# Phase A and B token order moved to chunk-offset-major, with a simpler u reshuffle through DRAM and some stores moved to another DMA queue

A Trainium2 kernel in Tile, reviewed for correctness before it was run.

## The reference

~~~python
import math
import jax, jax.numpy as jnp
from jax import lax
import numpy as np
D_MODEL = 2048
BATCH = 1
SEQ = 512
DEPTH = 2
N_A_LAYERS = DEPTH // 2
N_B_LAYERS = DEPTH - N_A_LAYERS
S5_WIDTH = D_MODEL
S5_GROUP = 16
S5_GROUPS = S5_WIDTH // S5_GROUP
S5_STATE = 64
DT_MIN = 1e-3
DT_MAX = 1e-1
FOX_HEAD_DIM = 128
FOX_HEADS = D_MODEL // FOX_HEAD_DIM
FOX_WIDTH = FOX_HEADS * FOX_HEAD_DIM
Q_BLOCK = 128
RMS_EPS = 1e-6
NEG_INF = -1e30
kernel_name = "yoco_s5_fox_hybrid"
F32 = jnp.float32
def rmsnorm(x, g):
    xf = x.astype(F32)
    y = xf * lax.rsqrt(jnp.mean(xf * xf, axis=-1, keepdims=True) + RMS_EPS)
    return (y * g.astype(F32)).astype(x.dtype)
def s5_ssm(u, a_re, a_im, log_dt, b_re, b_im, c_re, c_im, d_skip):
    bsz, seq, _ = u.shape
    uf = u.astype(F32).reshape(bsz, seq, S5_GROUPS, S5_GROUP)
    dt = jnp.exp(log_dt.astype(F32))[:, None]
    ar = a_re.astype(F32)
    ai = a_im.astype(F32)
    mag = jnp.exp(ar * dt)
    abar_re = mag * jnp.cos(ai * dt)
    abar_im = mag * jnp.sin(ai * dt)
    den = ar * ar + ai * ai
    nr = abar_re - 1.0
    coef_re = (nr * ar + abar_im * ai) / den
    coef_im = (abar_im * ar - nr * ai) / den
    bu_re = jnp.einsum('bsgc,gpc->bsgp', uf, b_re.astype(F32))
    bu_im = jnp.einsum('bsgc,gpc->bsgp', uf, b_im.astype(F32))
    x_re = coef_re * bu_re - coef_im * bu_im
    x_im = coef_re * bu_im + coef_im * bu_re
    shape_a = (1, seq, S5_GROUPS, S5_STATE)
    a_seq_re = jnp.broadcast_to(abar_re, shape_a)
    a_seq_im = jnp.broadcast_to(abar_im, shape_a)
    def combine(left, right):
        a1r, a1i, b1r, b1i = left
        a2r, a2i, b2r, b2i = right
        return (a2r * a1r - a2i * a1i,
                a2r * a1i + a2i * a1r,
                a2r * b1r - a2i * b1i + b2r,
                a2r * b1i + a2i * b1r + b2i)
    _, _, h_re, h_im = lax.associative_scan(combine, (a_seq_re, a_seq_im, x_re, x_im), axis=1)
    y = (jnp.einsum('bsgp,gcp->bsgc', h_re, c_re.astype(F32))
         - jnp.einsum('bsgp,gcp->bsgc', h_im, c_im.astype(F32)))
    y = y + d_skip.astype(F32).reshape(S5_GROUPS, S5_GROUP) * uf
    return y.reshape(bsz, seq, S5_WIDTH)
def s5_layer(h, g_pre, g_post, w_in, a_re, a_im, log_dt, b_re, b_im, c_re, c_im, d_skip, w_glu, b_glu, w_out):
    xn = rmsnorm(h, g_pre)
    uz = xn @ w_in
    u, z = jnp.split(uz, 2, axis=-1)
    y = s5_ssm(u, a_re, a_im, log_dt, b_re, b_im, c_re, c_im, d_skip)
    y = jax.nn.gelu(y)
    y = y * jax.nn.sigmoid(y @ w_glu.astype(F32) + b_glu.astype(F32))
    y = y.astype(h.dtype) * jax.nn.silu(z)
    return h + rmsnorm(y @ w_out, g_post)
def shared_kv(h, g_kv, w_kv, b_f):
    bsz, seq, _ = h.shape
    kvf = rmsnorm(h, g_kv) @ w_kv
    k = kvf[..., :FOX_WIDTH]
    v = kvf[..., FOX_WIDTH:2 * FOX_WIDTH]
    f_logit = kvf[..., 2 * FOX_WIDTH:]
    k = k.reshape(bsz, seq, FOX_HEADS, FOX_HEAD_DIM).transpose(0, 2, 1, 3)
    v = v.reshape(bsz, seq, FOX_HEADS, FOX_HEAD_DIM).transpose(0, 2, 1, 3)
    log_f = jax.nn.log_sigmoid(f_logit.astype(F32) + b_f.astype(F32))
    cum = jnp.cumsum(log_f, axis=1).transpose(0, 2, 1)
    return k, v, cum
def fox_attention(q, k, v, cum):
    bsz, nh, seq, dh = q.shape
    nblk = seq // Q_BLOCK
    qb = q.reshape(bsz, nh, nblk, Q_BLOCK, dh).transpose(2, 0, 1, 3, 4)
    cb = cum.reshape(bsz, nh, nblk, Q_BLOCK).transpose(2, 0, 1, 3)
    kpos = jnp.arange(seq)
    scale = dh ** -0.5
    def block(args):
        q_i, c_i, i = args
        s = jnp.einsum('bhqd,bhkd->bhqk', q_i, k, preferred_element_type=F32) * scale
        s = s + c_i[..., :, None] - cum[:, :, None, :]
        qpos = i * Q_BLOCK + jnp.arange(Q_BLOCK)
        s = jnp.where(kpos[None, :] <= qpos[:, None], s, NEG_INF)
        p = jax.nn.softmax(s, axis=-1)
        return jnp.einsum('bhqk,bhkd->bhqd', p.astype(v.dtype), v)
    o = lax.map(block, (qb, cb, jnp.arange(nblk)))
    return o.transpose(1, 2, 0, 3, 4).reshape(bsz, nh, seq, dh)
def fox_layer(h, g_pre, g_post, w_in, w_out, k, v, cum):
    bsz, seq, _ = h.shape
    qz = rmsnorm(h, g_pre) @ w_in
    q, z = jnp.split(qz, 2, axis=-1)
    q = q.reshape(bsz, seq, FOX_HEADS, FOX_HEAD_DIM).transpose(0, 2, 1, 3)
    o = fox_attention(q, k, v, cum)
    o = o.transpose(0, 2, 1, 3).reshape(bsz, seq, FOX_WIDTH)
    o = o.astype(h.dtype) * jax.nn.silu(z)
    return h + rmsnorm(o @ w_out, g_post)
def setup_inputs(seed: int = 0) -> dict:
    key = jax.random.key(seed)
    ks = jax.random.split(key, 24)
    nrm = lambda k, shp, s: jax.random.normal(k, shp, F32) * s
    n = jnp.arange(S5_STATE, dtype=F32)
    a_re = -0.5 + nrm(ks[4], (N_A_LAYERS, S5_GROUPS, S5_STATE), 0.01)
    a_im = math.pi * n + nrm(ks[5], (N_A_LAYERS, S5_GROUPS, S5_STATE), 0.01)
    log_dt = jax.random.uniform(ks[6], (N_A_LAYERS, S5_GROUPS), F32, math.log(DT_MIN), math.log(DT_MAX))
    return {
        "x": nrm(ks[0], (BATCH, SEQ, D_MODEL), 1.0),
        "norm_pre": 1.0 + nrm(ks[1], (DEPTH, D_MODEL), 0.02),
        "norm_post": 1.0 + nrm(ks[2], (DEPTH, D_MODEL), 0.02),
        "s5_w_in": nrm(ks[3], (N_A_LAYERS, D_MODEL, 2 * S5_WIDTH), D_MODEL ** -0.5),
        "s5_a_re": a_re,
        "s5_a_im": a_im,
        "s5_log_dt": log_dt,
        "s5_b_re": nrm(ks[7], (N_A_LAYERS, S5_GROUPS, S5_STATE, S5_GROUP), (2 * S5_GROUP) ** -0.5),
        "s5_b_im": nrm(ks[8], (N_A_LAYERS, S5_GROUPS, S5_STATE, S5_GROUP), (2 * S5_GROUP) ** -0.5),
        "s5_c_re": nrm(ks[9], (N_A_LAYERS, S5_GROUPS, S5_GROUP, S5_STATE), S5_STATE ** -0.5),
        "s5_c_im": nrm(ks[10], (N_A_LAYERS, S5_GROUPS, S5_GROUP, S5_STATE), S5_STATE ** -0.5),
        "s5_d": nrm(ks[11], (N_A_LAYERS, S5_WIDTH), 1.0),
        "s5_w_glu": nrm(ks[12], (N_A_LAYERS, S5_WIDTH, S5_WIDTH), S5_WIDTH ** -0.5),
        "s5_b_glu": nrm(ks[13], (N_A_LAYERS, S5_WIDTH), 0.01),
        "s5_w_out": nrm(ks[14], (N_A_LAYERS, S5_WIDTH, D_MODEL), S5_WIDTH ** -0.5),
        "kv_norm": 1.0 + nrm(ks[15], (D_MODEL,), 0.02),
        "kv_w": nrm(ks[16], (D_MODEL, 2 * FOX_WIDTH + FOX_HEADS), D_MODEL ** -0.5),
        "kv_b_f": jax.random.uniform(ks[17], (FOX_HEADS,), F32, 2.0, 7.0),
        "fox_w_in": nrm(ks[18], (N_B_LAYERS, D_MODEL, 2 * FOX_WIDTH), D_MODEL ** -0.5),
        "fox_w_out": nrm(ks[19], (N_B_LAYERS, FOX_WIDTH, D_MODEL), FOX_WIDTH ** -0.5),
    }
def reference(x, norm_pre, norm_post, s5_w_in, s5_a_re, s5_a_im, s5_log_dt, s5_b_re, s5_b_im,
              s5_c_re, s5_c_im, s5_d, s5_w_glu, s5_b_glu, s5_w_out, kv_norm, kv_w, kv_b_f,
              fox_w_in, fox_w_out):
    h = x
    k = v = cum = None
    for layer in range(DEPTH):
        if layer < N_A_LAYERS:
            i = layer
            h = s5_layer(h, norm_pre[layer], norm_post[layer], s5_w_in[i], s5_a_re[i], s5_a_im[i],
                         s5_log_dt[i], s5_b_re[i], s5_b_im[i], s5_c_re[i], s5_c_im[i], s5_d[i],
                         s5_w_glu[i], s5_b_glu[i], s5_w_out[i])
        else:
            if layer == N_A_LAYERS:
                k, v, cum = shared_kv(h, kv_norm, kv_w, kv_b_f)
            j = layer - N_A_LAYERS
            h = fox_layer(h, norm_pre[layer], norm_post[layer], fox_w_in[j], fox_w_out[j], k, v, cum)
    return h
_drawn_inputs = setup_inputs
def setup_inputs(seed=0):
    import zlib
    import numpy as np
    out = dict(_drawn_inputs(seed))
    spreads = {}
    factors = {'s5_a_re': 8.0, 's5_b_glu': 8.0, 'kv_norm': 3.721}
    for name, (base, spread) in spreads.items():
        noise = np.random.default_rng([zlib.crc32(name.encode()), seed]).standard_normal(out[name].shape)
        drawn = base * np.exp(spread * noise) if base else spread * noise
        out[name] = __import__('jax').numpy.asarray(drawn.astype(out[name].dtype))
    for name, factor in factors.items():
        out[name] = (out[name] * factor).astype(out[name].dtype)
    return out
~~~

## The kernel before

This version passed the check below.

Parts that the change does not touch are left out, as marked.

~~~python
import math
from contextlib import ExitStack
import numpy as np
import concourse.bass as bass
import concourse.bacc as bacc
import concourse.tile as tile
from concourse import mybir
from concourse.bass_utils import run_bass_kernel_spmd
F32 = mybir.dt.float32
F32R = mybir.dt.float32r
I32 = mybir.dt.int32
AF = mybir.ActivationFunctionType
ALU = mybir.AluOpType
AX = mybir.AxisListType
PSUM = bass.MemoryType.PSUM
DRAM = bass.MemoryType.DRAM
P = 128
S = 512
NQ = 4
CL = 8
NC = S // CL
EPS = 1e-6
MAGIC = 12582912.0
# ... lines 24 to 38 left out
EXP_C = [1.0, 0.5, 1.0 / 6, 1.0 / 24, 1.0 / 120, 1.0 / 720, 1.0 / 5040]
SIN_C = _series(_f_sin, 0.0, (math.pi / 2) ** 2 * 1.01, 6)
COS_C = _series(_f_cos, 0.0, (math.pi / 2) ** 2 * 1.01, 6)
ATH_C = _series(_f_atanh, 0.0, 1.0 / 9, 7)
# ... lines 43 to 47 left out
class Kern:
# ... lines 49 to 102 left out
    def bank(self, tag="b", name="bank"):
        return self.pp.tile([P, S], F32, tag=tag, name=name, bufs=(3 if tag == "proj" else 5))
    def piece(self, src, scale=None, pool=None, urgent=True, eng=None):
# ... lines 106 to 108 left out
        with self.tc.high_priority() if urgent else ExitStack():
            raw = self.wp.tile(shp, F32, tag="wraw", name="wraw", bufs=4)
# ... lines 111 to 113 left out
            hi = wp.tile(shp, F32R, tag=f"whi{n}", name="whi", bufs=2)
            lo = wp.tile(shp, F32R, tag=f"wlo{n}", name="wlo", bufs=2)
            self.act(hi, raw)
            (eng if eng and scale is None else nc.vector).tensor_tensor(lo, raw, hi, op=ALU.subtract)
        return hi, lo
    def stream(self, items, urgent=True):
        self.items, self.ready = list(items), []
        self.ahead(urgent)
    def ahead(self, urgent=True):
        if self.items and len(self.ready) < 1:
            key, w, scale, *eng = self.items.pop(0)
# ... lines 125 to 129 left out
    def mm3(self, ps, hi, lo, xh, xl, k):
        mm = self.nc.tensor.matmul
        mm(ps, lhsT=hi, rhs=xh, start=(k == 0), stop=False)
        mm(ps, lhsT=lo, rhs=xh, start=False, stop=False)
        mm(ps, lhsT=hi, rhs=xl, start=False, stop=(k == self.K - 1))
    def proj(self, key, xh, xl, parts=None):
        nc, K = self.nc, self.K
# ... lines 137 to 149 left out
    def values(self, key, xh, xl, nproj):
# ... lines 151 to 153 left out
        w = pcs[0][0].shape[-1]
        ps = [self.bank("proj" if b < nproj else "b", "v")[:, :w] for b in range(S // P)]
        hk = K // len(pcs)
        for k in range(K):
            hi, lo = (v[:, k % hk, :] for v in pcs[k // hk])
            for b, o in enumerate(ps):
                bs = slice(b * P, (b + 1) * P)
                nc.tensor.matmul(o, lhsT=xh[k][:, bs], rhs=hi, start=(k == 0), stop=False)
                nc.tensor.matmul(o, lhsT=xh[k][:, bs], rhs=lo, start=False, stop=False)
                nc.tensor.matmul(o, lhsT=xl[k][:, bs], rhs=hi, start=False, stop=(k == K - 1))
        self.ahead()
        return ps
    def tok_stage(self, w, g, xh, xl, slot, done, then=None):
        nc, K, D = self.nc, self.K, self.D
        nb = S // P
        gb = self.tp.tile([P, D], F32, tag="gb", name="gb")
        nc.sync.dma_start(gb, bass.AP(g.tensor, g.offset, [[0, P], [1, D]]))
        W = min(S, D)
        nch = D // W
        parts = [(c, 0, W) for c in range(nch - 1)] + [(nch - 1, 0, W // 2), (nch - 1, W // 2, W // 2)]
        ss = [self.cp.tile([P, 1, len(parts)], F32, tag=f"ss{b}", name="ss", bufs=2) for b in range(nb)]
# ... lines 175 to 178 left out
        def mm(ps, b, k, hi, lo):
            bs = slice(b * P, (b + 1) * P)
            nc.tensor.matmul(ps, lhsT=xh[k][:, bs], rhs=hi, start=(k == 0), stop=False)
            nc.tensor.matmul(ps, lhsT=xh[k][:, bs], rhs=lo, start=False, stop=False)
            nc.tensor.matmul(ps, lhsT=xl[k][:, bs], rhs=hi, start=False, stop=(k == K - 1))
        def evac(n, b, ps):
            c, f0, fw = parts[n]
            o = og[c, b][:, f0:f0 + fw]
            junk = self.tp.tile([P, fw], F32, tag="junk", name="junk", bufs=2)
# ... lines 188 to 190 left out
        for n, (c, f0, fw) in enumerate(parts):
            kk = min(K, 1024 // fw)
            src = lambda k: w[c, :, k:k + kk, f0:f0 + fw]
            if n < last:
                tags = ["b"] * 4 if n % 2 == 0 else ["proj"] * 3 + ["b"]
                ps = [self.bank(tags[b], f"tok{b}")[:, :fw] for b in range(nb)]
                for k in range(0, K, kk):
# ... lines 198 to 201 left out
                for b in range(nb):
                    evac(n, b, ps[b])
            else:
                pcs = [self.piece(src(k), pool=None if x > 1 else (self.tp, "2"))
                       for x, k in enumerate(range(0, K, kk))]
                for b in range(nb):
# ... lines 208 to 218 left out
    def rsqrt(self, ss, scale, out_scale=1.0):
        nb = ss.shape[1]
        m = self.cp.tile([P, 4, nb], F32, tag=f"rs_m{nb}", name="rs_m", bufs=2)
# ... lines 222 to 227 left out
        self.ts(x, src, scale * f, ALU.mult, EPS * f, ALU.add)
        self.ts(y.bitcast(I32), x.bitcast(I32), 1, ALU.logical_shift_right)
        self.ts(y.bitcast(I32), y.bitcast(I32), -1.0, ALU.mult, float(0x5F3759DF - 0x400000 + 0x40000000), ALU.add)
        for _ in range(3):
            if nb == 1:
                self.ts(a, y, y, ALU.mult, x, ALU.mult)
                self.ts(y, a, 1.5, ALU.add, y, ALU.mult)
            else:
                self.tt(a, y, y, ALU.mult)
                self.tt(a, a, x, ALU.mult)
                self.stt(y, a, 1.5, y, ALU.add, ALU.mult)
        return y
    def rows(self, r, out, pool, tag):
        nc = self.nc
        nb = S // P
        rb = pool.tile([P, nb, P], F32, tag=tag, name="rs_b", bufs=2 if tag == "ev" else 1)
        with self.tc.high_priority():
            nc.vector.tensor_copy(rb, r.unsqueeze(2).to_broadcast([P, nb, P]))
        ps = self.bank(name="rows")
        for b in range(nb):
            nc.tensor.matmul(ps[:, b * P:(b + 1) * P], lhsT=rb[:, b, :], rhs=self.ident, start=True, stop=True)
        self.act(out, ps)
    def ssm_params(self, i):
        nc, NG = self.nc, self.NG
        sp = self.sp
        A, E, R, CO = self.AP, self.E, self.R, self.CO
        s1 = sp.tile([P, 16, NG], F32, tag="Bt", name="scr1")
        s2 = sp.tile([P, 17, NG], F32, tag="tmp", name="scr2")
        s3 = sp.tile([P, 15, NG], F32, tag="BT", name="scr3")
        ar, ai, ld, dt, x, t, n, r, q, mag, den, nr = (s1[:, k, :] for k in range(12))
        th3, cs3, sn3 = (s2[:, k:k + 3] for k in (8, 11, 14))
        nc.scalar.dma_start(s1[:, 0:3, :], i["ssm_a"])
        self.exp_acc(dt, ld, t, n, r, q)
        self.tt(x, ar, dt, ALU.mult)
# ... lines 262 to 304 left out
        w3, w4 = (s3[:, x:x + 6].rearrange("p a g -> p (a g)").rearrange("p (g l b) -> p g l b", l=2, b=3)
                  for x in (2, 8))
        e = lambda b: (c[:, :, :, b], si[:, :, :, b])
        self.csq_unit(*e(2), *e(1), g)
        self.csq_unit(*e(4), *e(2), g)
# ... lines 310 to 313 left out
    def ssm_group(self, i, q0, nq):
        nc, sp = self.nc, self.sp
        bc = [P, nq, 32]
        B4 = self.B4 = sp.tile([P, nq, 3, 16], F32, tag="B4", name="B4")
        Ca = sp.tile([P, nq, 16, 2], F32, tag="Ca", name="Ca")
        Cb = sp.tile([P, nq, 16, 2], F32, tag="Cb", name="Cb")
        self.C4 = [v.rearrange("p q c s -> p q (c s)") for v in (Ca, Cb)]
        braw = sp.tile([P, nq, 3, 16], F32, tag="braw", name="braw")
        nc.sync.dma_start(braw[:, :, 1:3], i["ssm_b"][:, q0:q0 + nq])
        nc.sync.dma_start(Ca, i["ssm_c"][:, q0:q0 + nq])
        self.act(braw[:, :, 0], braw[:, :, 2], scale=-1.0)
        co = lambda c: self.CO[:, c, q0:q0 + nq].unsqueeze(2).to_broadcast(bc)
        two = lambda v, s: v[:, :, s:s + 2].rearrange("p q s c -> p q (s c)")
        t = sp.tile(bc, F32, tag="tmp", name="gt")
        self.tt(two(B4, 1), two(braw, 1), co(0), ALU.mult)
# ... lines 329 to 333 left out
    def ssm_tables(self, i, j):
# ... lines 335 to 339 left out
        T = {}
        Bt = sp.tile([P, NQ, 2, 16, CL], F32, tag="Bt", name="Bt")
        bv = Bt.rearrange("p q s c t -> p q (s c) t")
        bc = [P, NQ, 32, CL]
        pw = lambda c: self.AP[:, c, qs, 0:CL].unsqueeze(2).to_broadcast(bc)
        vv = lambda s: self.B4[:, ql:ql + NQ, s:s + 2].rearrange("p q s c -> p q (s c)").unsqueeze(3).to_broadcast(bc)
        t = sp.tile(bc, F32, tag="tmp", name="btt")
        self.tt(bv, pw(0), vv(1), ALU.mult)
        self.tt(t, pw(1), vv(0), ALU.mult)
        self.tt(bv, bv, t, ALU.add)
        BT = T["BT"] = sp.tile([P, NQ, 2, P], F32, tag="BT", name="BT")
# ... lines 351 to 356 left out
        rot = T["rot"] = sp.tile([P, NQ, 3, NC], F32, tag="rot", name="rot")
        rv = rot[:, :, 1:3].rearrange("p q s (a b) -> p q (s a) b", b=8)
        bc = [P, NQ, 16, 8]
        e8 = lambda s: self.E[:, qs, 1, s:s + 2].rearrange("p q s a -> p q (s a)").unsqueeze(3).to_broadcast(bc)
        e1 = lambda s: self.E[:, qs, 0, 1 + s].unsqueeze(2).to_broadcast(bc)
        t = sp.tile(bc, F32, tag="tmp", name="rt")
        self.tt(rv, e8(1), e1(0), ALU.mult)
# ... lines 364 to 366 left out
        dec = T["dec"] = self.dec[j % 2]
        self.act(dec[:, :, :, 1:], self.R[:, qs].unsqueeze(2).unsqueeze(3).to_broadcast([P, NQ, 2, NC - 1]))
        return T
    def ssm_kernel(self, j, T):
# ... lines 371 to 373 left out
        Et = T["E"] = sp.tile([P, NQ, CL + 1, 16, 2], F32, tag="Et", name="Et", bufs=2)
        ev = Et.rearrange("p q t c s -> p q t (c s)")
        bc = [P, NQ, CL + 1, 32]
        pe = lambda c: self.AP[:, c, qs, :].unsqueeze(3).to_broadcast(bc)
        ve = lambda s: self.C4[s][:, ql:ql + NQ].unsqueeze(2).to_broadcast(bc)
        t = sp.tile(bc, F32, tag="tmp", name="ett")
        self.tt(ev, pe(0), ve(0), ALU.mult)
# ... lines 381 to 387 left out
        for q in range(NQ):
            for c in range(2):
                nc.tensor.matmul(kps[32 * q:32 * q + 32, :], lhsT=bb[:, q, c].rearrange("p g c -> p (g c)"),
                                 rhs=Et[:, q, 0:CL, :, c].rearrange("p t c -> p (t c)"),
                                 start=(c == 0), stop=(c == 1))
        kt = self.ktp[j % 2]
        self.stt(kt[:, 112:P], self.eye16, self.vec["d"][:, j:j + 1], kps[:, :16], ALU.mult, ALU.add)
        self.act(kt[:, P:240], kps[:, 16:])
        kd = self.dp.tile([8, 16, 240], F32, tag="kd", name="kd", bufs=2)
        nc.sync.dma_start(kd.rearrange("g c n -> (g c) n"), kt)
        M = T["M"] = sp.tile([P, 8, P], F32, tag="M", name="M", bufs=2)
        for g in range(8):
            s = kd[g]
            nc.sync.dma_start(M[:, g, :], bass.AP(s.tensor, s.offset, [[240, 16], [16, 8], [1, P]]))
    def ssm_u(self, j, ps):
        nc, sp = self.nc, self.sp
        u = sp.tile([P, CL, NC], F32, tag="u", name="u", bufs=2)
        self.tt(u.rearrange("p t k -> p k t"), ps.rearrange("p (k t) -> p k t", t=CL),
                self.rstd.rearrange("p (k t) -> p k t", t=CL), ALU.mult)
        ub = self.dp.tile([16, CL, 8, NC], F32, tag="ub", name="ub", bufs=2)
        for t in range(CL):
            nc.sync.dma_start(ub[:, CL - 1 - t].rearrange("c g k -> g c k"), u[:, t, :])
        U = sp.tile([P, 8, NC], F32, tag="U", name="U", bufs=3)
        nc.sync.dma_start(U, ub.rearrange("c t g k -> (c t) g k"))
        return U
    def ssm_scan(self, j, U, T):
        nc, sp = self.nc, self.sp
        X = self.bank(name="xps").rearrange("p (q c k) -> p q c k", q=NQ, c=2)
        for q in range(NQ):
            for c in range(2):
                for g in range(2):
                    pg = slice(64 * g, 64 * g + 64)
                    nc.tensor.matmul(X[pg, q, c], lhsT=T["BT"][:, q, c, pg], rhs=U[:, 2 * q + g, :],
                                     start=True, stop=True)
        rot = T["rot"]
        bc = [P, NQ, 2, NC]
        c_ = rot[:, :, 1:2].to_broadcast(bc)
        t = sp.tile(bc, F32, tag="rt2", name="zt")
        Z = sp.tile(bc, F32, tag="Z", name="Z")
# ... lines 427 to 429 left out
        G = sp.tile(bc, F32, tag="X", name="G")
        fl = lambda v: v.rearrange("p q c k -> p (q c k)")
        nc.vector.tensor_tensor_scan(fl(G), fl(T["dec"]), fl(Z), 0.0, op0=ALU.mult, op1=ALU.add)
        t = sp.tile(bc, F32, tag="rt2", name="ht")
        W = sp.tile(bc, F32, tag="Z", name="hw")
        self.tt(t, rot[:, :, ::2], G[:, :, ::-1], ALU.mult)
        self.tt(W, G, c_, ALU.mult)
        for h in range(2):
            ph = slice(64 * h, 64 * h + 64)
            self.tt(self.Hbd[ph, :, :, h, 1:], W[ph, :, :, :NC - 1], t[ph, :, :, :NC - 1], ALU.add)
    def ssm_y(self, j, U, T):
        nc, sp = self.nc, self.sp
        yps = self.bank(name="yps").rearrange("p (g k) -> p g k", k=NC)
        H, Et, M = self.Hbd, T["E"], T["M"]
        for q in range(NQ):
            o = yps[:, 2 * q:2 * q + 2, :].rearrange("p g k -> p (g k)")
            for c in range(2):
                nc.tensor.matmul(o, lhsT=Et[:, q, 1:CL + 1, :, c].rearrange("p t c -> p (t c)"),
                                 rhs=H[:, q, c].rearrange("p g k -> p (g k)"), start=(q == c == 0), stop=False)
        for g in range(2 * NQ):
            for h in range(2):
                ph = slice(64 * h, 64 * h + 64)
                nc.tensor.matmul(yps[ph, g, :], lhsT=M[:, g, ph], rhs=U[:, g, :],
                                 start=False, stop=(g == 2 * NQ - 1))
        g_ = sp.tile([P, 8, NC], F32, tag="gy", name="gy", bufs=2)
        self.act(g_, yps, AF.Gelu_apprx_tanh)
        for g in range(8):
            nc.sync.dma_start(self.y_d[j][g].rearrange("c t k -> t c k"), g_[:, g, :])
    def silu2(self, out, z):
        self.act(out, z, AF.Tanh, scale=0.5)
        self.stt(out, out, 1.0, z, ALU.add, ALU.mult)
    def setup(self, i):
        nc, K, tc = self.nc, self.K, self.tc
        op = lambda name, **kw: self.ctx.enter_context(tc.tile_pool(name=name, bufs=1, **kw))
        cp = self.cp = op("const")
        self.wp = op("w")
        self.ap_ = op("acts")
        self.dp = op("dram", space=DRAM)
        self.pp = op("psum", space=PSUM)
        names = ["pre0", "pre1", "kv", "d", "b"]
        vecs = cp.tile([P, len(names), K], F32, name="vecs")
        nc.sync.dma_start(vecs, i["vecs"])
        self.ident = cp.tile([P, P], F32, name="ident")
        nc.gpsimd.dma_start(self.ident, i["c_ident"])
        self.eye16 = cp.tile([P, 16], F32, name="eye16")
        nc.gpsimd.dma_start(self.eye16, i["c_eye16"])
        self.vec = {n: vecs[:, x, :] for x, n in enumerate(names)}
        self.rstd = cp.tile([P, S], F32, name="rstd")
        self.y_d = [self.dp.tile([8, 16, CL, NC], F32, name=f"y_d{k}") for k in range(K)]
        self.z_d = [self.dp.tile([P, S], F32, name=f"z_d{k}") for k in range(K)]
        self.h_d = [self.dp.tile([P, K * P], F32, name=f"h_d{b}") for b in range(S // P)]
    def act_tile(self, which, k, dt=F32R):
        return self.ap_.tile([P, S], dt, tag=f"{which}{k}", name=f"{which}{k}")
    def load(self, src, name):
        t = self.tp.tile([P, S], F32, tag="ld", name=name, bufs=3)
        self.nc.sync.dma_start(t, src)
        return t
    def order_a(self):
        K = self.K
# ... lines 489 to 513 left out
    def phase_a(self, i):
        nc, K, D, tc = self.nc, self.K, self.D, self.tc
        self.NG = NQ * K
        with ExitStack() as ctx:
            sp = self.sp = ctx.enter_context(tc.tile_pool(name="ssm", bufs=1))
            self.AP = sp.tile([P, 2, self.NG, CL + 1], F32, name="apow")
            self.E = sp.tile([P, self.NG, 2, 3, 8], F32, name="phasors")
            self.R = sp.tile([P, self.NG], F32, name="rdec")
            self.CO = sp.tile([P, 3, self.NG], F32, name="coef")
            seq = self.order_a()
            ws = [((c, j), i["w_in"][j + (K if c == "z" else 0)], None) for c, j in seq if c in "uz"]
            xin = [("ga", 1), ("gt", 1), ("X", 1), ("Z", 1), ("rt2", 1), ("gy", 2), ("gy", 2),
                   ("u", 2), ("u", 2), ("U", 3), ("U", 3), ("U", 3), ("rot", 1), ("braw", 1),
                   ("zt", 2), ("zt", 2)]
            assert K <= len(xin)
            zero = sp.tile([P, S], F32, tag="BT", name="zero")
            nc.vector.memset(zero, 0.0)
            warm = self.bank(name="warm")
            for _ in range(5):
                nc.tensor.matmul(warm, lhsT=zero[:, :P], rhs=zero, start=True, stop=True)
            self.dec = [sp.tile([P, NQ, 2, NC], F32, name=f"dec{b}") for b in range(2)]
            self.bb = [sp.tile([P, NQ, 2, 2, 16], F32, name=f"bb{b}") for b in range(2)]
            self.ktp = [sp.tile([P, 240], F32, name=f"ktp{b}") for b in range(2)]
            self.Hbd = sp.tile([P, NQ, 2, 2, NC], F32, name="hbd")
# ... lines 538 to 543 left out
            def w_part(n, k0):
                if k0 % hk == 0:
                    shp = [P, hk, P]
                    raw = self.wp.tile(shp, F32, tag="wraw", name="wraw", bufs=4)
                    p2, th, tl, b = (self.wp, "whi", "wlo", 2) if k0 == 0 else (sp, "M", "Et", 2)
                    hl[n] = (raw, p2.tile(shp, F32R, tag=th, name="whi", bufs=b),
                             p2.tile(shp, F32R, tag=tl, name="wlo", bufs=b))
                    two[n].append(hl[n][1:])
                r, h, l = (v[:, k0 % hk:k0 % hk + q4] for v in hl[n])
                nc.sync.dma_start(r, ws[n][1][:, k0:k0 + q4, :])
                self.act(h, r)
                self.tt(l, r, h, ALU.subtract)
            def x_part(k):
                tg, nb_ = xin[k]
                x = sp.tile([P, S], F32, tag=tg, name="xin", bufs=nb_)
                nc.sync.dma_start(x, i["xT"][k])
                h, l = self.act_tile("ah", k), self.act_tile("al", k)
                g = self.vec["pre0"][:, k:k + 1]
# ... lines 562 to 565 left out
            for k in range(0, K, q4):
# ... lines 567 to 570 left out
                for k_ in range(k + 2, k + q4):
                    x_part(k_)
            self.weng = nc.sync
            self.stream(ws[2:], urgent=False)
            nb, W = S // P, min(S, D)
            nch = D // W
            ssx = self.cp.tile([P, nb, nch], F32, name="ssx")
            for b in range(nb):
                for c in range(nch):
                    tg, nb_ = xin[nch * b + c]
                    x = sp.tile([P, W], F32, tag=tg, name="xtok", bufs=nb_)
                    nc.sync.dma_start(x, i["x"][b * P:(b + 1) * P, c * W:(c + 1) * W])
                    self.act(x, x, AF.Square, accum_out=ssx[:, b, c:c + 1])
            self.weng = nc.gpsimd
            first = [self.bank("proj", "proj") for _ in range(2)]
            for k in range(K):
# ... lines 587 to 589 left out
            T, U = {}, {}
            for n, (c, j) in enumerate(seq):
                if n < 2:
                    ps = first[n]
                elif c in "zu":
                    ps = self.proj((c, j), xh, xl)
                if seq[n + 1:n + 2] == [("u", 0)]:
                    with tc.high_priority():
                        rstd = self.rsqrt(ssx, 1.0 / D)
                if (c, j) == ("z", K - 1):
                    self.z_last = ps
                elif c == "z":
                    z = sp.tile([P, S], F32, tag="zt", name="zt", bufs=2)
                    self.act(z, ps)
                    (nc.sync if n < 2 else nc.scalar).dma_start(self.z_d[j], z)
                elif c == "u":
                    if j == 0:
                        self.rows(rstd, self.rstd, sp, "gt")
                    U[j] = self.ssm_u(j, ps)
                elif c == "tab":
                    T[j] = self.ssm_tables(i, j)
                elif c == "ker":
                    self.ssm_kernel(j, T[j])
                elif c == "scan":
                    self.ssm_scan(j, U[j], T[j])
                elif c == "y":
                    self.ssm_y(j, U[j], T[j])
                if n == 0:
                    self.ssm_params(i)
    def load_y(self, i, pool):
        nc, K = self.nc, self.K
        yh, yl, pcs = [], [], []
        ys = [pool.tile([P, S], F32, name=f"yld{k}") for k in range(K)]
        for k, y in enumerate(ys):
            nc.sync.dma_start(y, self.y_flat(k))
        hk = min(8, K)
        for k, y in enumerate(ys):
            if k % hk == 0:
                pcs.append(self.piece(i["w_glu"][0][:, k:k + hk, :], urgent=False))
            h, l = self.act_tile("ah", k), self.act_tile("al", k)
            self.split(y, h, l)
            yh.append(h)
            yl.append(l)
            if k == hk - 1:
                z = pool.tile([P, S], F32, name="z_last")
                self.act(z, self.z_last)
                nc.scalar.dma_start(self.z_d[K - 1], z)
        self.stream([(("g", f), i["w_glu"][f], None) for f in range(1, K)])
        self.ready.insert(0, (("g", 0), pcs))
        return yh, yl
    def y_flat(self, k):
        return self.y_d[k].rearrange("g c t k -> (g c) (t k)")
    def phase_b(self, i, yh, yl):
        nc, K, tp = self.nc, self.K, self.tp
        nat = lambda v: v.rearrange("p (k t) -> p t k", t=CL)
        tk = lambda v: v.rearrange("p (t k) -> p t k", t=CL)
        hb = self.cp.tile([P, K], F32, name="hb")
        self.ts(hb, self.vec["b"], 0.5, ALU.mult)
        for f in range(K):
            z = self.load(self.z_d[f], "zld")
            y = self.load(self.y_flat(f), "yld2")
            t1 = tp.tile([P, S], F32, tag="t1", name="gth", bufs=2)
            self.tt(z, z, self.rstd, ALU.mult)
            self.act(t1, z, AF.Tanh, scale=0.5)
            self.stt(z, t1, 1.0, z, ALU.add, ALU.mult)
            self.tt(tk(y), nat(z), tk(y), ALU.mult)
            ps = self.proj(("g", f), yh, yl)
            th = tp.tile([P, S], F32, tag="t1", name="gth", bufs=2)
            self.act(th, ps, AF.Tanh, scale=0.5, bias=hb[:, f:f + 1])
            self.stt(th, th, 1.0, y, ALU.add, ALU.mult)
            self.split(tk(th), nat(self.BH[:, f]), nat(self.BL[:, f]))
    def phase_c(self, i):
        nc, K, D, tp = self.nc, self.K, self.D, self.tp
        BH, BL = self.BH, self.BL
        nb = S // P
        W = min(S, D)
        nch, nf = D // W, W // P
        xs = {}
        for b in range(nb):
            for c in range(nch):
                x = xs[c, b] = self.act_tile("ah", nb * c + b, F32)[:, :W]
                nc.sync.dma_start(x, i["x"][b * P:(b + 1) * P, c * W:(c + 1) * W])
        ss2 = self.cp.tile([P, nb, nch], F32, tag="ss", name="ss2", bufs=2)
        hs = {}
        def done(b, og, ss):
# ... lines 675 to 679 left out
            for c in range(nch):
                nc.sync.dma_start(self.h_d[b][:, c * W:(c + 1) * W], og[c])
        def then(b):
            for c in range(nch):
                ps = self.bank("b" if c % 2 else "proj", "hT")[:, :W].rearrange("p (f t) -> p f t", t=P)
                for f in range(nf):
                    nc.tensor.transpose(ps[:, f], hs[c, b][:, f * P:(f + 1) * P], self.ident)
                o = (slice(None), slice(c * nf, (c + 1) * nf), slice(b * P, (b + 1) * P))
                self.split(ps, BH[o], BL[o])
        slot = lambda n: self.act_tile("al", n, F32)[:, :W]
        self.tok_stage(i["w_out"], i["g_post0"], self.bh, self.bl, slot, done, then)
        items = self.items_d(i)
        self.stream([w + (nc.gpsimd,) for w in items])
        t2 = (nb - 2) * P
        self.ps0 = self.proj(("k", 0), self.bh, self.bl,
                             [(0, t2, None), (t2, S, lambda: (then(nb - 2), then(nb - 1)))])
        for b in range(nb):
            for c in range(nch):
                junk = tp.tile([P, W], F32, tag="junk", name="junk", bufs=2)
                self.act(junk, hs[c, b], AF.Square, accum_out=ss2[:, b, c:c + 1])
        self.rcol = self.rsqrt(ss2, 1.0 / D)
    def v_groups(self):
        K = self.K
        out, h = [], 0
        while h < K:
            n = min(2 if h == 0 else S // P, K - h)
            out.append((h, n))
            h += n
        return out
    def order_d(self):
        K = self.K
        out, late = [], False
        vs = [h for h, _ in self.v_groups()]
        for h in range(K):
            if h == 0:
                steps, late = "kvqzs", True
            elif h == K - 1:
                steps = "qtkoszo" if late else "qkoszo"
            elif h in vs:
                steps, late = ("kt" if late else "k") + "qovszt", False
            else:
                steps, late = ("ktqozs" if late else "koqzs"), True
            out += [(c, h) for c in steps]
        return out
    def items_d(self, i):
        K = self.K
        kv, g1 = self.vec["kv"], self.vec["pre1"]
        src = {"k": lambda h: (i["kv_k"][h], kv), "q": lambda h: (i["w_fox"][h], g1),
               "v": lambda h: (i[f"kv_v{h}"], kv), "z": lambda h: (i["w_fox"][K + h], g1)}
        return [((c, h),) + src[c](h) for c, h in self.order_d() if c in src]
    def forget(self, i, ps):
# ... lines 731 to 734 left out
        tri, ones, bf = cons[:, :P], cons[:, P:2 * P], cons[:, 2 * P:2 * P + 16]
        nc.sync.dma_start(cons[:, :2 * P], i["c_tri"])
        self.mask = cp.tile([P, P], F32, name="mask")
        nc.gpsimd.dma_start(self.mask, i["c_mask"])
        nc.sync.dma_start(bf, bass.AP(i["b_f"].tensor, i["b_f"].offset, [[0, P], [1, 16]]))
        tmp = self.act_tile("ah", K - 1, F32).rearrange("p (n b h) -> p n b h", b=nb, h=16)
        v, a, t, n, r, q, e, lf = (tmp[:, x] for x in range(8))
# ... lines 742 to 755 left out
    def cumulate(self, tri, ones, lf, row):
# ... lines 757 to 759 left out
        cps = self.bank(name="cum")[:, :16 * nb].rearrange("p (b h) -> p b h", h=16)
        nc.tensor.matmul(cps, lhsT=tri, rhs=lf, start=True, stop=False)
        for b in range(nb - 1):
            nc.tensor.matmul(cps[:, b + 1:], lhsT=ones, rhs=lf[:, b:b + 1].to_broadcast([P, nb - 1 - b, 16]),
                             start=False, stop=(b == nb - 2))
        self.cq = cp.tile(shp, F32, name="cq")
# ... lines 766 to 770 left out
        self.c_d = self.dp.tile([16, S], F32, name="c_d")
        nc.sync.dma_start(self.c_d, row)
    def gates(self, h):
# ... lines 774 to 776 left out
        B = ap.tile([P, nb, P], F32, tag="ck", name="ck")
        nc.sync.dma_start(B.rearrange("p b k -> p (b k)"), bass.AP(src.tensor, src.offset, [[0, P], [1, S]]))
        Bm = ap.tile([P, nb, P], F32, tag="ckm", name="ckm")
        nc.gpsimd.tensor_tensor(Bm, B, self.mask.unsqueeze(1).to_broadcast([P, nb, P]), op=ALU.add)
        return B.rearrange("p b k -> p (b k)"), Bm
    def scores(self, h, kh, kl, qh, ql):
# ... lines 783 to 786 left out
        st = ap.tile([P, 3, nb], F32, tag="sst", name="sst", bufs=2)
        for b in range(nb):
# ... lines 789 to 794 left out
            with self.tc.high_priority():
# ... lines 796 to 799 left out
                p = ap.tile([P, w], F32, tag=f"P{b}", name=f"P{b}")
# ... lines 801 to 807 left out
    def transp(self, Ps):
# ... lines 809 to 811 left out
        for k in range(nb):
# ... lines 813 to 816 left out
            h = ap.tile([P, n], F32R, tag=f"PTh{k}", name=f"PTh{k}")
            l = ap.tile([P, n], F32R, tag=f"PTl{k}", name=f"PTl{k}")
# ... lines 819 to 821 left out
    def v_home(self, h, w):
# ... lines 823 to 826 left out
        if n <= 2:
            own = self.atp.tile([P, 2, nb, 2 * P], F32R, tag="v", name="v")
# ... lines 829 to 831 left out
        if len(tiles) < 2 * nb:
            own = self.atp.tile([P, 2 * nb, S // 2], F32R, tag="v", name="v")
# ... lines 834 to 836 left out
    def pv(self, h, PT, v, silz):
# ... lines 838 to 849 left out
        t = self.atp.tile([P, S], F32, tag="ev", name="oz", bufs=2)
# ... lines 851 to 854 left out
    def phase_d(self, i):
# ... lines 856 to 858 left out
        with ExitStack() as ctx:
            ap = self.atp = ctx.enter_context(tc.tile_pool(name="att", bufs=1, reuse_waits="tile"))
            def pair(ps, tag, s):
                e = ap.tile([P, S], F32, tag="ev", name=f"{tag}e", bufs=2)
                self.stt(e, ps, s, self.rstd, ALU.mult, ALU.mult)
                a = ap.tile([P, S], F32R, tag=f"{tag}h", name=f"{tag}h")
                b = ap.tile([P, S], F32R, tag=f"{tag}l", name=f"{tag}l")
# ... lines 866 to 873 left out
            for c, h in self.order_d():
# ... lines 875 to 879 left out
                elif c == "v":
                    vw = P * dict(self.v_groups())[h]
                    vh, vl = self.v_home(h, vw)
                    vps = self.values((c, h), hh, hl, 3 if h else 2)
                    if h == 0:
                        self.rows(self.rcol, self.rstd, ap, "ev")
                        gates = self.forget(i, vps)
                        kh, kl = pair(self.ps0, "k", 1.0)
# ... lines 888 to 892 left out
                elif c == "z":
                    ps = self.proj((c, h), hh, hl, halves(step_t) if h == K - 1 else
                                   halves(lambda: self.cumulate(*gates)) if h == 0 else None)
                    z = ap.tile([P, S], F32, tag="ev", name="ze", bufs=2)
                    sz = ap.tile([P, S], F32, tag="sz", name="sz")
                    self.tt(z, ps, self.rstd, ALU.mult)
                    self.silu2(sz, z)
                elif c == "s":
                    st["Ps"] = self.scores(h, kh, kl, qh, ql)
                elif c == "t":
                    step_t()
                else:
                    v = vs[max(g for g in vs if g <= len(oh))]
                    a, b = self.pv(len(oh), st["PT"], v, sz)
# ... lines 907 to 909 left out
    def phase_e(self, i, out, oh, ol):
        nc, D = self.nc, self.D
        nb = S // P
        W = min(S, D)
        nch = D // W
        hs = {}
        hb, ob = (self.bp.tile([P, D // P * S], F32, tag=t, name=t + "e") for t in ("BH", "BL"))
        flat = lambda v, n: v[:, n * W:(n + 1) * W]
        for b in range(nb):
            for c in range(nch):
                h = hs[c, b] = flat(hb, nb * c + b)
                nc.sync.dma_start(h, self.h_d[b][:, c * W:(c + 1) * W])
        def done(b, og, ss):
            r = self.rsqrt(ss, 1.0 / (4.0 * D), 0.5)
            for c in range(nch):
                h = hs[c, b]
                self.stt(h, og[c], r, h, ALU.mult, ALU.add)
                nc.sync.dma_start(out[b * P:(b + 1) * P, c * W:(c + 1) * W], h)
        self.tok_stage(i["w_fo"], i["g_post1"], oh, ol, lambda n: flat(ob, n), done)
    def run(self, i, out):
        tc, nc = self.tc, self.nc
        self.setup(i)
        self.weng = nc.gpsimd
        self.phase_a(i)
        pool = lambda c, n: c.enter_context(tc.tile_pool(name=n, bufs=1, reuse_waits="tile"))
        with ExitStack() as c:
            yh, yl = self.load_y(i, pool(c, "ys"))
        self.bp = pool(self.ctx, "breg")
        self.BH, self.BL = (self.bp.tile([P, self.K, S], F32R, tag=n, name=n) for n in ("BH", "BL"))
        self.bh, self.bl = ([v[:, k] for k in range(self.K)] for v in (self.BH, self.BL))
        with ExitStack() as c:
            self.tp = pool(c, "tmpb")
            self.phase_b(i, yh, yl)
        self.weng = nc.sync
        with ExitStack() as c:
            self.tp = pool(c, "tmpc")
            self.phase_c(i)
        oh, ol = self.phase_d(i)
        with ExitStack() as c:
            self.tp = pool(c, "tmpe")
            self.phase_e(i, out, oh, ol)
def layouts(inp):
    g = {k: np.ascontiguousarray(np.asarray(v)) for k, v in inp.items()}
    D = g["x"].shape[-1]
    K = D // P
    c = np.ascontiguousarray
    def wt(w, n=P):
        return c(w.reshape(K, P, -1, n).transpose(2, 1, 0, 3))
    def wc(w):
        return c(w.reshape(K, P, -1, min(S, D)).transpose(2, 1, 0, 3))
    def vec(v):
        return v.reshape(K, P).T
    a = {}
    a["x"] = g["x"][0]
    a["xT"] = c(g["x"][0].T).reshape(K, P, S)
    a["w_in"] = wt(g["s5_w_in"][0])
    a["w_glu"] = wt(g["s5_w_glu"][0])
    a["w_out"] = wc(g["s5_w_out"][0])
    a["kv_k"] = wt(g["kv_w"][:, :D])
    v = g["kv_w"][:, D:2 * D]
    H = K
    heads = np.arange(16) % H
    h = 2
    a["kv_v0"] = wt(np.concatenate([v[:, :2 * P], g["kv_w"][:, 2 * D:][:, heads]], 1), 2 * P + 16)[0]
    while h < K:
        n = min(S // P, K - h)
        a[f"kv_v{h}"] = wt(v[:, h * P:(h + n) * P], n * P)[0]
# ... lines 977 to 983 left out
    NG = D // 32
    def st(v):
        return v.reshape(NG, P).T
    ld = np.repeat(g["s5_log_dt"][0][:, None], 64, 1)
    a["ssm_a"] = c(np.stack([st(g["s5_a_re"][0]), st(g["s5_a_im"][0]), st(ld)], 1))
    a["ssm_b"] = c(np.stack([g[n][0].reshape(NG, P, 16).transpose(1, 0, 2) for n in ("s5_b_re", "s5_b_im")], 2))
    a["ssm_c"] = c(np.stack([g[n][0].reshape(NG, 2, 16, 64).transpose(1, 3, 0, 2).reshape(P, NG, 16)
                             for n in ("s5_c_re", "s5_c_im")], 3))
    a["c_ident"] = np.eye(P, dtype=np.float32)
# ... lines 993 to 996 left out
def build(nc, arrays, D):
    K = D // P
    ins = {k: nc.dram_tensor(k, v.shape, mybir.dt.from_np(v.dtype), kind="ExternalInput").ap()
           for k, v in arrays.items()}
    out = nc.dram_tensor("out", (S, D), F32, kind="ExternalOutput").ap()
    with tile.TileContext(nc) as tc, ExitStack() as ctx:
        Kern(tc, ctx, D).run(ins, out)
def kernel(**inputs):
    arrays, D = layouts(inputs)
    nc = bacc.Bacc("TRN2", target_bir_lowering=False, num_devices=1)
    build(nc, arrays, D)
    r = run_bass_kernel_spmd(nc, [arrays], core_ids=[0])
    return np.asarray(r.results[0]["out"]).reshape(1, S, D)
~~~

## The change

The input `xT` is laid out on the host with each row ordered by offset within a chunk, then by chunk. The first-layer projections, the row scale `rstd` and the gate `z` then share the order that the SSM stage and `y_d` already use. This turns the strided `u` write and the strided gate read of `z` into accesses whose innermost step is 1. It also replaces eight small stores per `u` block with one contiguous 128-partition store, the time reversal being done when `u` is written. The `y_d` stores and most `z_d` stores move to the GpSimd queue so that the sync and scalar queues are freer.

~~~diff
--- before.py
+++ after.py
@@ -236,17 +236,19 @@
                 self.tt(a, y, y, ALU.mult)
                 self.tt(a, a, x, ALU.mult)
                 self.stt(y, a, 1.5, y, ALU.add, ALU.mult)
         return y
-    def rows(self, r, out, pool, tag):
+    def rows(self, r, out, pool, tag, chunked=False):
         nc = self.nc
         nb = S // P
         rb = pool.tile([P, nb, P], F32, tag=tag, name="rs_b", bufs=2 if tag == "ev" else 1)
         with self.tc.high_priority():
             nc.vector.tensor_copy(rb, r.unsqueeze(2).to_broadcast([P, nb, P]))
         ps = self.bank(name="rows")
         for b in range(nb):
             nc.tensor.matmul(ps[:, b * P:(b + 1) * P], lhsT=rb[:, b, :], rhs=self.ident, start=True, stop=True)
+        if chunked:
+            out, ps = out.rearrange("p (t k) -> p t k", t=CL), ps.rearrange("p (k t) -> p t k", t=CL)
         self.act(out, ps)
     def ssm_params(self, i):
         nc, NG = self.nc, self.NG
         sp = self.sp
@@ -401,15 +403,14 @@
             nc.sync.dma_start(M[:, g, :], bass.AP(s.tensor, s.offset, [[240, 16], [16, 8], [1, P]]))
     def ssm_u(self, j, ps):
         nc, sp = self.nc, self.sp
         u = sp.tile([P, CL, NC], F32, tag="u", name="u", bufs=2)
-        self.tt(u.rearrange("p t k -> p k t"), ps.rearrange("p (k t) -> p k t", t=CL),
-                self.rstd.rearrange("p (k t) -> p k t", t=CL), ALU.mult)
-        ub = self.dp.tile([16, CL, 8, NC], F32, tag="ub", name="ub", bufs=2)
-        for t in range(CL):
-            nc.sync.dma_start(ub[:, CL - 1 - t].rearrange("c g k -> g c k"), u[:, t, :])
+        tk = lambda v: v.rearrange("p (t k) -> p t k", t=CL)
+        self.tt(u[:, ::-1], tk(ps), tk(self.rstd), ALU.mult)
+        ub = self.dp.tile([8, 16, CL, NC], F32, tag="ub", name="ub", bufs=2)
+        nc.sync.dma_start(ub.rearrange("g c t k -> (g c) t k"), u)
         U = sp.tile([P, 8, NC], F32, tag="U", name="U", bufs=3)
-        nc.sync.dma_start(U, ub.rearrange("c t g k -> (c t) g k"))
+        nc.sync.dma_start(U, ub.rearrange("g c t k -> (c t) g k"))
         return U
     def ssm_scan(self, j, U, T):
         nc, sp = self.nc, self.sp
         X = self.bank(name="xps").rearrange("p (q c k) -> p q c k", q=NQ, c=2)
@@ -453,9 +454,9 @@
                                  start=False, stop=(g == 2 * NQ - 1))
         g_ = sp.tile([P, 8, NC], F32, tag="gy", name="gy", bufs=2)
         self.act(g_, yps, AF.Gelu_apprx_tanh)
         for g in range(8):
-            nc.sync.dma_start(self.y_d[j][g].rearrange("c t k -> t c k"), g_[:, g, :])
+            nc.gpsimd.dma_start(self.y_d[j][g].rearrange("c t k -> t c k"), g_[:, g, :])
     def silu2(self, out, z):
         self.act(out, z, AF.Tanh, scale=0.5)
         self.stt(out, out, 1.0, z, ALU.add, ALU.mult)
     def setup(self, i):
@@ -600,12 +601,12 @@
                     self.z_last = ps
                 elif c == "z":
                     z = sp.tile([P, S], F32, tag="zt", name="zt", bufs=2)
                     self.act(z, ps)
-                    (nc.sync if n < 2 else nc.scalar).dma_start(self.z_d[j], z)
+                    (nc.sync if n < 2 else nc.gpsimd).dma_start(self.z_d[j], z)
                 elif c == "u":
                     if j == 0:
-                        self.rows(rstd, self.rstd, sp, "gt")
+                        self.rows(rstd, self.rstd, sp, "gt", True)
                     U[j] = self.ssm_u(j, ps)
                 elif c == "tab":
                     T[j] = self.ssm_tables(i, j)
                 elif c == "ker":
@@ -651,9 +652,9 @@
             t1 = tp.tile([P, S], F32, tag="t1", name="gth", bufs=2)
             self.tt(z, z, self.rstd, ALU.mult)
             self.act(t1, z, AF.Tanh, scale=0.5)
             self.stt(z, t1, 1.0, z, ALU.add, ALU.mult)
-            self.tt(tk(y), nat(z), tk(y), ALU.mult)
+            self.tt(y, z, y, ALU.mult)
             ps = self.proj(("g", f), yh, yl)
             th = tp.tile([P, S], F32, tag="t1", name="gth", bufs=2)
             self.act(th, ps, AF.Tanh, scale=0.5, bias=hb[:, f:f + 1])
             self.stt(th, th, 1.0, y, ALU.add, ALU.mult)
@@ -960,9 +961,9 @@
     def vec(v):
         return v.reshape(K, P).T
     a = {}
     a["x"] = g["x"][0]
-    a["xT"] = c(g["x"][0].T).reshape(K, P, S)
+    a["xT"] = c(g["x"][0].T.reshape(D, NC, CL).transpose(0, 2, 1)).reshape(K, P, S)
     a["w_in"] = wt(g["s5_w_in"][0])
     a["w_glu"] = wt(g["s5_w_glu"][0])
     a["w_out"] = wc(g["s5_w_out"][0])
     a["kv_k"] = wt(g["kv_w"][:, :D])
~~~

## The check

The check is the build for the chip, then a run in the instruction-level simulator with its race detector on. The run must end, and the outputs must be finite and agree with the reference within bounds. The ways it can end:

A. it passes
B. a data race: two accesses to the same memory (SBUF, PSUM or DRAM) that nothing orders, a PSUM bank conflict among them
C. a semaphore race: a wait that different increments can meet, or an increment or clear that is not ordered with a wait and can change what the wait sees
D. deadlock or hang: instructions wait on each other for ever, whether the build finds the cycle, the simulator stops, or the run times out
E. NaN or inf turns up in an output or on the way
F. wrong values: finite, but they differ from the reference by more than the check allows
G. a read of memory that was never written or still holds another tile's data, or an access out of bounds
H. the build refuses the kernel: no space, an operand or instruction that the hardware rules do not allow, or a check of the builder such as low-precision accumulation
I. the chip stops the program with an error

## The review, before the run

The main risk is one missed consumer of the old token order, so every producer and consumer was followed.

**Host layout.** `reshape(D, NC, CL).transpose(0, 2, 1)` puts token `k*8+t` at column `t*64+k`. `c(...)` makes it contiguous before `.reshape(K, P, S)`. In the visible code only `x_part` reads `xT`. The sums of squares and the residual use `i["x"]`, which is unchanged.

**rstd.** The matmuls in `rows` leave token `b*128+n` at that same PSUM column. With `chunked`, `ps` is viewed `"p (k t) -> p t k"` and `out` `"p (t k) -> p t k"`. Column `t*64+k` therefore receives token `k*8+t`, matching the projections. The phase D call, `self.rows(self.rcol, self.rstd, ap, "ev")`, keeps the default and restores natural order before `pair` uses it. No visible code between phase B and that call reads `self.rstd`.

**u to U.** This is the place that deserves the least trust.
- Before: `ub[c, 7-t, g, k] = u[16g+c, t, k]`, then `U[8c+t', g, k] = u[16g+c, 7-t', k]`.
- Now: `self.tt(u[:, ::-1], tk(ps), tk(self.rstd), ALU.mult)` stores the value for offset `t` at row `7-t`. The store gives `ub[g, c, t', k]` = value at offset `7-t'`. The load `"g c t k -> (c t) g k"` puts it at `U[8c+t', g, k]`, which is the same result.
- The merge is legal: the `c` stride is 8·64 = 512 elements and the `t` stride is 64, so `(c t)` is one dimension of 128 steps of 64. `g` steps 8192.
- The reversed view is on a free dimension, and the old code already reads `G[:, :, ::-1]`. As an output it starts at element 448, steps -64 eight times and covers all 512 elements. `u` is fully written before its DMA.

**Gate in phase B.** `z_d` now holds `(t k)` data for every block, including `z_last`, which is copied from the same kind of projection. `z*rstd`, the tanh and `self.tt(y, z, y, ALU.mult)` all match `y_flat`, `"(g c) (t k)"`. The GLU projection takes `yh`/`yl` in that order too. `self.split(tk(th), nat(self.BH[:, f]), ...)` still converts to natural order, so phase C is unaffected.

**Ordering.** `ub`, `y_d` and `z_d` are DRAM pool tiles, so the framework orders each store before its load with semaphores. The Trainium skill page "DMA: Bandwidth & Descriptors" says that sharing a queue never ordered dependent DMAs, so the queue change removes no guarantee. The release of `g_`, `zt` and `u` counts every accessor, including GpSimd DMAs. That covers the reuse of phase A memory by the `ys` pool.

**GpSimd DMA legality.** The stores are fp32 to fp32 between SBUF and DRAM, with no PSUM operand and no transpose mode. Each `y_d` store is 128 runs of 64 floats. The same shape pair, `"c t k -> t c k"` against `[128, 64]`, was already accepted on sync. GpSimd already issues weight loads in this phase.

**Slots and deadlock.** Tags, buffer counts, tile sizes and first-write order are unchanged. `ub` still holds 65,536 floats with two buffers, and `u` and `U` are untouched. A weight DMA and a `y` store now share one in-order queue. The scheduler picks that order from ready work, so no cycle appears.

**PSUM and numerics.** Bank use and start/stop flags are the same. The sums over model width are the same with columns permuted. `rows` reads one whole bank through a strided view on ScalarE, which is legal fp32 access.

What remains open is the omitted helpers (`tt`, `act`, `proj`) and how the tools treat a reversed output view.

A 88%, B 2%, C 1%, D 2%, E 0.5%, F 3%, G 1%, H 2%, I 0.5%

Forecast: A

## The result

The version passed the check. It also gave the right result on a Trainium2 chip.

## Which parts matter

Each of these was run through the same check:

- the change without its part at lines 405 to 411 (from `self.tt(u.rearrange("p t k -> p k t"), ps.rearrange("p (k t) -> p k t"`) of the kernel before: gave wrong values ("output 0 (1, 512, 2048): relative error 1.049e+00 (under 2e-2 is asked for); farthest at (0, 388, 143): 6.148199081420898 for -3.0215840339660645")
- the change without its part at lines 457 to 457 (from `nc.sync.dma_start(self.y_d[j][g].rearrange("c t k -> t c k"), g_[:, g,`) of the kernel before: passed the check
- the change without its part at lines 604 to 607 (from `(nc.sync if n < 2 else nc.scalar).dma_start(self.z_d[j], z)`) of the kernel before: passed the check

## Why

The change holds because every place in phases A and B that depends on token order was moved together, and each index map closes.

**Projections.** `reshape(D, NC, CL).transpose(0, 2, 1)` puts token `8k+t` at column `64t+k` of `xT`. The matmuls sum over model width, so this permutes output columns and leaves each sum alone. `u` and `z` therefore leave `proj` in `(t k)` order.

**u to U.** `self.tt(u[:, ::-1], tk(ps), tk(self.rstd), ALU.mult)` writes offset `t` into row `7-t`. One store fills `ub` as `(g c) t k`, and the load `"g c t k -> (c t) g k"` gives `U[8c+t', g, k]` the value at offset `7-t'`. That is what the old pair of transfers gave.

A run decides that this part is needed. With lines 405 to 411 left as before, the error was 1.049 where under 2e-2 is asked for. The old view `"p (k t) -> p k t"` takes column `8k+t` for token `8k+t`, but that column now holds another token in all but 8 of the 512 columns. The state-space scan then sees a shuffled sequence. Dropping only the `::-1` would reverse the offsets inside each chunk; that is not run.

**Gate.** `z_d`, `self.rstd` and `y_flat` are all `(t k)`, so `self.tt(y, z, y, ALU.mult)` pairs equal tokens. Keeping `nat(z)` there would gate `y` with other tokens' `z`; not run. `self.split(tk(th), nat(self.BH[:, f]), nat(self.BL[:, f]))` returns to natural order, so phase C needs no change.

**rstd.** With `chunked`, `rows` sends column `8k+t` of its bank to column `64t+k`. The phase D call keeps the default, because its data is in natural order again.

The check does not show that this is needed. The left-out range 604 to 607 ends on the call `self.rows(rstd, self.rstd, sp, "gt")`, so that run also lost the argument `True`. By the index maps, its `rstd` was in natural order against `(t k)` data, and it still passed.

The inputs offer a reason. `x` is unit normal over 2048 columns, so a token's mean square varies by about sqrt(2/2048) = 3.1 percent and its `rstd` by about 1.6 percent. Using another token's value is off by about 2.2 percent in root mean square, and the residual sum dilutes that. This is an estimate, not a measurement.

**Ordering and queues.** `ub`, `y_d` and `z_d` are pool tiles in DRAM, so the framework places semaphores between each store and its load, whichever engine issues it. With line 457 restored to `nc.sync`, the check passed. It also passed with the `z_d` store back on `nc.scalar` and the `rows` argument dropped. The GpSimd queue is therefore not needed for the correctness of these stores.

**Not settled.** No run separates the `z_d` queue from the `rows` argument. Leaving out the gate line or the host layout alone is not run. No time is shown, so the runs say nothing of speed.

## On a chip

Little is left open on the values, since the result states that this version also gave the right result on a Trainium2 chip. Speed stays open: the Trainium skill's page "SBUF — State Buffer" says that a DMA issued from GpSimd can stall while VectorE holds the shared port, and no timing is shown for the stores that were moved.

## The review in hindsight

The forecast was right. The deciding step was writing out `U[8c+t', g, k]` before and after the change, with the reversal and the mergeable `(c t)` strides. The run without lines 405 to 411 confirms that this was the place to distrust. The argument that a changed issuing queue removes no guarantee also agrees with the two queue runs.

There is one real gap. The review traced `rstd` as one more order-dependent consumer and did not ask how large a slip there would look. The input code would have shown it: `x` is `nrm(ks[0], (BATCH, SEQ, D_MODEL), 1.0)`, so `rstd` is nearly equal for all tokens. By the estimate above, a wrong order there moves a typical value by about two percent. The run that lost `True` from the `rows` call passed, so for this line only the index reading stands as proof, not the check.

## What to carry to other kernels

When a change permutes an axis, list every producer and consumer of that axis and write the index map of each before and after. A single consumer left in the old order gave a relative error of 1.049 here. Also ask how much the permuted quantity varies along the axis: a per-token scale that is almost constant can sit in the wrong order and still pass a 2e-2 bound, so a pass does not prove that line. A DMA moved to another queue keeps its order when semaphores carry it and the waits are placed on the queue that now issues it, as the framework does here; sharing a queue does not by itself order dependent transfers.
